# A change to a kernel

A Trainium2 kernel in raw Bass. Each change is traced through the code before it is run; then its result is given, and at the end why.

## The inputs

From the reference program:

~~~python
D_MODEL = 2048
BATCH = 1
SEQ = 256
DEPTH = 1
ALPHA = (2.0 * DEPTH) ** 0.25
BETA = (8.0 * DEPTH) ** -0.25
LN_EPS = 1e-5
RMS_EPS = 1e-5
SSD_D_INNER = 2 * D_MODEL
SSD_HEAD_DIM = 64
SSD_N_HEADS = SSD_D_INNER // SSD_HEAD_DIM
SSD_N_GROUPS = 8
SSD_HEADS_PER_GROUP = SSD_N_HEADS // SSD_N_GROUPS
SSD_D_STATE = 128
SSD_CONV_W = 4
SSD_CONV_DIM = SSD_D_INNER + 2 * SSD_N_GROUPS * SSD_D_STATE
SSD_CHUNK = 128
GLA_N_HEADS = 4
GLA_D_KEY = D_MODEL // 2
GLA_D_VALUE = D_MODEL
GLA_HEAD_K = GLA_D_KEY // GLA_N_HEADS
GLA_HEAD_V = GLA_D_VALUE // GLA_N_HEADS
GLA_GATE_RANK = 16
GLA_GATE_NORMALIZER = 16.0
GLA_CHUNK = 64
D_FF = 4 * D_MODEL
IN_SPLIT_SIZES = (SSD_D_INNER, SSD_CONV_DIM, SSD_N_HEADS, GLA_D_KEY, GLA_D_KEY, GLA_D_VALUE, GLA_D_VALUE, GLA_GATE_RANK, D_MODEL, D_MODEL)
D_IN_PROJ = SSD_D_INNER + SSD_CONV_DIM + SSD_N_HEADS + 2 * GLA_D_KEY + 2 * GLA_D_VALUE + GLA_GATE_RANK + 2 * D_MODEL
_first_inputs = first_inputs
DEPTH_2 = 2
GRID_W = 64
def setup_inputs(seed=0):
    out = dict(first_inputs(seed))
    for name, value in second_inputs(seed + 1).items():
        if name != "x":
            out[name + "_2"] = value
    return out
def setup_inputs(seed=0):
    import zlib
    import numpy as np
    out = dict(_drawn_inputs(seed))
    spreads = {}
    factors = {'norm_pre_2': 4.485,
     'norm_post_2': 6.879,
     'a_q_norm_2': 8.0,
     'a_k_norm_2': 8.0,
     'b_q_norm_2': 8.0,
     'b_kv_norm_2': 8.0,
     'c_rpb_2': 8.0}
    for name, (base, spread) in spreads.items():
        noise = np.random.default_rng([zlib.crc32(name.encode()), seed]).standard_normal(out[name].shape)
        drawn = base * np.exp(spread * noise) if base else spread * noise
        out[name] = __import__('jax').numpy.asarray(drawn.astype(out[name].dtype))
    for name, factor in factors.items():
        out[name] = (out[name] * factor).astype(out[name].dtype)
    return out
~~~

## The kernel

This version passes the check below. Parts that the changes do not touch are left out, as marked.

~~~python
from contextlib import ExitStack
import numpy as np
import concourse.bass as bass
import concourse.mybir as mybir
F32 = mybir.dt.float32
F32R = mybir.dt.float32r
ALU = mybir.AluOpType
ACT = mybir.ActivationFunctionType
AX = mybir.AxisListType.X
P = 128
S = 256
NT = S // P
# ... lines 13 to 20 left out
DRAIN, STORE = 3, 5
LEAD = 6
SSD_FIRST, SSD_PACE = 54, 26
GLA_PACE = 26
LOWER_FIRST = 8
SSD_IN = 2 * D
SSD_G, SSD_HG, SSD_P, SSD_N = 8, 8, 64, 128
SSD_H = SSD_G * SSD_HG
# ... lines 29 to 34 left out
GLA_H, GLA_K, GLA_V, GLA_C, GLA_R = 4, 256, 512, 64, 16
# ... lines 36 to 40 left out
COL_DT = COL_XBC + SSD_IN + 2 * SSD_G * SSD_N
COL_Q = COL_DT + SSD_H
COL_K = COL_Q + GLA_H * GLA_K
COL_V = COL_K + GLA_H * GLA_K
# ... lines 45 to 74 left out
CH = SSD_HG * SSD_P
HB = SSD_HG // 2
DEC_PARTS = tuple((t, hb) for t in range(NT) for hb in range(2))
SSD_UPPER = 4
# ... lines 79 to 87 left out
SSD_STEP = {"load": 0, "u": 3, "taps": (4, 6, 10, 12), "second": 2, "fourth": 9, "dec": 6, "cb": 8, "z": 12, "x": 14, "y": 18, "off": 21, "out": 25}
# ... lines 89 to 91 left out
GLA_STEP = {"gk": 0, "qk": 3, "cs": 8, "att": 13, "o": 17, "out": 20}
# ... lines 93 to 109 left out
    def __init__(self, nc, ctx, name, values, engines="pe act dve"):
# ... lines 111 to 113 left out
class Block:
    def __init__(self, number, first, weight, x0, kts, n, kind, info, every):
        self.number, self.first, self.weight, self.x0, self.kts, self.n = number, first, weight, x0, kts, n
        self.kind, self.info, self.every = kind, info, every
# ... lines 118 to 120 left out
        self.last = first + self.pieces - 1
        self.order, self.tiles = list(range(self.pieces)), None
        self.before, self.ends, self.flush = [], False, False
# ... lines 124 to 128 left out
    def drain_at(self):
        return min(DRAIN, self.pieces - 1)
# ... lines 131 to 133 left out
def in_turn(blocks):
# ... lines 135 to 138 left out
    last = None
    for b in blocks:
        for q in range(b.pieces):
            name = b.halved.get(q)
            if group and name != last:
                close()
            last = name
# ... lines 146 to 178 left out
def turned_store(dma, to, tile, signal):
    for b in range(S // SQUARE):
        t, part = b * SQUARE // P, slice(b * SQUARE % P, b * SQUARE % P + SQUARE)
        dma(to[:, :, b, :].rearrange("m p f -> p m f"),
            tile[part, t, :].rearrange("p (m f) -> p m f", f=SQUARE)).then_inc(*signal())
# ... lines 184 to 195 left out
def schedule(i):
    blocks, sides = [], []
    def block(weight, x0, kts, n, kind, *info, every=2):
        first = blocks[-1].last + 1 if blocks else 0
        blocks.append(Block(len(blocks), first, weight, x0, kts, n, kind, info, every))
        return blocks[-1]
    def beside(b, name, *info, at=None):
        sides.append((b.first + (b.every - 1 if at is None else at), name, info))
    def edge_of(n, last):
        left = HALVED
        for b in reversed(last):
# ... lines 207 to 211 left out
        sides.append((b.last if b is last[-1] else last[-1].last, "edge", (n,)))
        if n < 3:
            last[-1].turns[last[-1].pieces - 1, 1] = (n, 0)
# ... lines 215 to 217 left out
        for m, at in enumerate(((0, 0), (2, 0), (3, 0), (1, 1), (3, 1), (5, 0), (4, 1))):
            b.turns[at] = (n, m + 1)
    w_in = i["w_in"][0]
    def into(col, every=1):
        return block(weight_at(w_in, col, BLK), 0, KT, BLK, "dram", "proj", col, every=every)
    w_dt, w_gk = weight_at(w_in, COL_DT, SSD_H), weight_at(w_in, COL_GK, GLA_R)
    into(COL_BC).before = [("start",)]
    block(lambda q: w_dt(q) + w_gk(q), 0, KT, SSD_H + GLA_R, "shared_in")
    beside(into(COL_BC + BLK), "shared", at=0)
    for j in range(2, 2 * SSD_G * SSD_N // BLK):
        into(COL_BC + j * BLK)
    for g in range(SSD_G):
# ... lines 230 to 236 left out
    for g in range(SSD_G):
        sides.append((SSD_FIRST + g * SSD_PACE, "ssd", (g,)))
    at = SSD_FIRST + SSD_G * SSD_PACE
    sides.append((at, "gla_begin", ()))
    for h in range(GLA_H):
        sides.append((at + 6 + h * GLA_PACE, "gla", (h,)))
    beside(blocks[-1], "lower", at=0)
# ... lines 244 to 248 left out
    beside(b, "heads_o", at=0)
# ... lines 250 to 275 left out
    for l in range(LAYERS):
        w_in2 = i["w_in_2"][l]
        def into2(col):
            return block(weight_at(w_in2, col, BLK), 0, KT, BLK, "dram", "proj2", col, l, every=1)
# ... lines 280 to 284 left out
        def up_q(col, n):
            block(weight_at(i["b_w_uq_2"][l], col, n), KT + 8, B_QL // P, n, "dram", "latent", col, l, every=1)
        def up_kv(col):
            block(weight_at(i["b_w_ukv_2"][l], col, BLK), KT + 12, B_KVL // P, BLK, "dram", "latent",
# ... lines 289 to 300 left out
        sides.append((begin + 2 * KT // QK + DRAIN, "latents", (l,)))
# ... lines 302 to 314 left out
        edge_of(2 + l, blocks[-2:])
    blocks[-1].ends = True
    sides.sort(key=lambda one: one[0])
    return blocks, sides
def emit(nc, ctx, values, i, out):
    tallies = []
    def tally(name, step=1):
        tallies.append(Tally(nc, ctx, name, values, step))
        return tallies[-1]
    def stage(name, engines="pe act dve"):
# ... lines 325 to 331 left out
    def scratch(name, shape):
        return nc.dram_tensor(name, shape, F32, kind="Internal").ap()
# ... lines 334 to 339 left out
    arena = sb("arena", [P, 14080])
# ... lines 341 to 344 left out
        def __init__(self, at=0):
# ... lines 346 to 356 left out
    before_proj = scratch("proj", [CONV_W - 1 + S, N_IN])
    dram = {
        "proj": before_proj[CONV_W - 1:, :],
# ... lines 360 to 363 left out
    proj, proj2 = rows(dram["proj"]), rows(dram["proj2"])
    gated = rows(scratch("gated", [S, D]))
    heads_y = turned_scratch("heads_y", SSD_G - SSD_UPPER)
    heads_o = turned_scratch("heads_o", GLA_H)
    hidden_by_feature = [turned_scratch(f"hidden{f}", NB - 1) for f in range(FF // D)]
    by_feature = {("proj", COL_BC + j * BLK): None for j in range(2 * SSD_G * SSD_N // BLK)}
    by_feature.update({("proj", COL_Q + j * BLK): None for j in range(2 * GLA_H * GLA_K // BLK)})
    by_feature.update({("proj2", col): None for col in (C2_Q, C2_K)})
    by_feature = {at: turned_scratch(f"{at[0]}_{at[1]}", 1)[0] for at in by_feature}
    skew = scratch("skew", [C_H * DR, GRID, P])
    decays = scratch("decays", [NT * SSD_H, P])
    blocks, sides = schedule(i)
    places = [(b, q) for b in blocks for q in range(b.pieces)]
    landed = [tally(f"raw{n}_landed", 16) for n in range(RAW_RING)]
    split_hi = tally("split_hi")
    split_lo = tally("split_lo")
    summed = tally("summed")
    drain_act = tally("drain_act")
    drain_dve = tally("drain_dve")
    stored = [tally(f"stored{n}", 16) for n in range(2)]
    branch_out = [tally(f"branch{n}_out", 16) for n in range(2)]
    load = [tally(f"load{n}", 16) for n in range(4)]
    half_in = [tally(f"half{n}_in", 16) for n in range(2)]
    gate_in = tally("gate_in", 16)
    hidden_out = [tally(f"hidden{n}_out", 16) for n in range(2)]
    hidden_in = [tally(f"hidden{n}_in", 16) for n in range(2)]
    total_in = tally("total_in", 16)
    columns_in = tally("columns_in", 16)
    bias_in = tally("bias_in", 16)
    post_in = [tally(f"post{j}_in", 16) for j in range(NB)]
    xr_in = [tally(f"xr{j}_in", 16) for j in range(NB)]
    ident_in = tally("ident_in", 16)
    first_in = [tally(f"first{p}_in", 16) for p in range(FINE)]
    second_in = [tally(f"second{p}_in", 16) for p in range(FINE)]
    zeros_out = tally("zeros_out", 16)
    taps_in = [tally(f"taps{n}_in", 16) for n in range(TAP_RING)]
# ... lines 400 to 405 stand in the diff
    shared = stage("shared", "pe act dve pool")
    ssd = stage("ssd")
    turned = stage("turned")
    gla = stage("gla")
    merge = stage("merge")
    total_up = stage("total", "act dve")
    edge = stage("edge")
    tail = tally("tail")
    hidden = stage("hidden", "pe act dve")
    unit = stage("unit")
    post = stage("post", "act dve")
    def both_landed(b):
        return [sent_off(c) for n in range(2) for c in [last_store(b, n)] if c is not None]
    def sent_off(c):
        return (branch_out if c.kind == "ssd_branch" else stored)[c.half][c.number]
    def last_store(b, half):
        done = [c for c in blocks[:b.number + 1] if c.half == half and c.kind in ("dram", "shared_in", "ssd_branch")]
        return done[-1] if done else None
    def store_before(b):
        return last_store(blocks[b.number - 1], b.half) if b.number else None
    def drained_by(b):
        if b.kind == "shared_in":
            return drain_act[b.number]
        return drain_dve[b.number] if b.own is None else edge.dve["sum", b.own, b.info[1], NT - 1]
    start_of = {}
    for b in blocks:
        start_of.setdefault((b.kind, *b.info), b)
    room = Room()
    xin = room(KT, S)
    room = Room()
# ... lines 436 to 450 left out
    xt = room(NT, CH)
# ... lines 452 to 463 left out
    gkw = room(GLA_H, GLA_K)
    g_q, g_k, g_v, g_g = room(GLA_K // P, S), room(GLA_K // P, S), room(NT, GLA_V), room(NT, GLA_V)
    gk = room(NT, GLA_K)
    dk, last = room(2, 2 * NT), room(2, 2 * NT)
# ... lines 468 to 475 left out
    g_o = room(NT, GLA_V)
# ... lines 477 to 540 left out
    def tensor():
# ... lines 542 to 566 left out
        def ssd_shared():
            yield 5
            pe.wait_ge(*ident_in[()])
            pe.wait_ge(*drain_act[start_of["shared_in",].number])
# ... lines 571 to 588 left out
        def ssd_group(g):
            yield SSD_STEP["cb"]
# ... lines 591 to 599 left out
            yield SSD_STEP["y"]
# ... lines 601 to 612 left out
            if g < SSD_UPPER:
                yield SSD_STEP["out"]
                pe.wait_ge(*ssd.dve["out", g])
                for t in range(NT):
                    turn(5 + t, xt[:, t, :]).then_inc(*ssd.pe("out", g, t))
        def gla_head(h):
            yield GLA_STEP["gk"]
            if h == 0:
                pe.wait_ge(*load[2]["low"])
                pe.wait_ge(*ssd.dve["out", SSD_G - 1])
# ... lines 623 to 629 left out
            yield GLA_STEP["cs"]
# ... lines 631 to 636 left out
            yield GLA_STEP["att"]
# ... lines 638 to 653 left out
            yield GLA_STEP["o"]
# ... lines 655 to 685 left out
        def attend(key, at, q_of, k_of, value, probs, pt, gate, rotated=None):
# ... lines 687 to 758 left out
        stages = {"start": at_start, "shared": ssd_shared, "ssd": ssd_group, "lower": nothing,
                  "gla_begin": nothing, "gla": gla_head, "heads_o": nothing, "sum_begins": nothing, "norm_weights": nothing,
                  "edge": nothing, "skew": nothing, "latents": latents, "grouped": grouped,
                  "latent_unit": latent_unit, "neighbour": neighbour, "post_begins": nothing, "hidden": nothing}
        def result(b):
            if b.kind == "gla_branch":
# ... lines 765 to 770 left out
            if b.kind == "hidden" and b.info[1] == NB - 1:
# ... lines 772 to 776 left out
        def factor_ready(b, q, ts):
# ... lines 778 to 783 left out
            if b.kind == "sum" and b.info[1] == 0 and q % 2 == 0:
# ... lines 785 to 793 left out
            if b.kind == "ssd_branch" and b.info[0] == 0:
# ... lines 795 to 799 left out
            if b.kind == "gla_branch" and b.info[0] == 0 and q % 2 == 0:
                pe.wait_ge(*merge.dve["o_lo", 2 * k + 1])
            if b.kind == "dram" and b.info[0] == "latent" and b.info[1] in (0, 2 * BLK) and q == 0:
                pe.wait_ge(*unit.dve["latent_lo", b.info[2], 1 if b.info[1] else 0, 1])
        def stream():
            beside = Beside(stages, sides)
            for b, q, ts in in_turn(blocks):
# ... lines 807 to 811 left out
                if q == 0 and ts[0] == 0:
# ... lines 813 to 815 left out
                    if b.number >= 2:
                        pe.wait_ge(*drained_by(blocks[b.number - 2]))
                if b.kind == "shared_in":
# ... lines 819 to 841 left out
                if b.number and q == b.drain_at and not (blocks[b.number - 1].flush or blocks[b.number - 1].own is not None):
                    result(blocks[b.number - 1])
# ... lines 844 to 850 left out
    def scalar():
        act = nc.scalar
        A = act.activation
        def convert(p):
            b, q = places[p]
# ... lines 856 to 890 left out
        def ssd_shared():
# ... lines 892 to 910 left out
            act.dma_start(decays, flat(t_b)).then_inc(*side_out("decays"))
        def ssd_group(g):
            if g == 0:
                all_stored(start_of["dram", "proj", COL_XBC])
                act.wait_ge(*side_out["decays"])
            else:
                all_stored(start_of["dram", "proj", COL_XBC + g * BLK])
                act.wait_ge(*ssd.pe["off", g - 1])
                act.wait_ge(*ssd.dve["squares", g - 1, 0])
            for c in range(CONV_T):
                block, at = divmod((c * SSD_G + g) * P, BLK)
                act.dma_start(uin[:, c:c + 1, :], turned_rows(by_feature["proj", COL_BC + block * BLK])[
# ... lines 923 to 934 left out
            yield SSD_STEP["second"]
            taps(1)
            yield SSD_STEP["u"]
# ... lines 938 to 945 left out
            yield SSD_STEP["dec"]
            act.wait_ge(*load[2]["ssd", g])
            act.wait_ge(*ssd.dve["gt", g])
            for t in range(NT):
                yield SSD_STEP["dec"] + t
# ... lines 951 to 956 left out
                    act.wait_ge(*ssd.act["lag", g, t, hb])
                    A(some, some, ACT.Exp, scale=-1.0).then_inc(*ssd.act("dec", g, t, hb))
            act.wait_ge(*ssd.dve["tap", g, 0])
            taps(2)
            yield SSD_STEP["cb"]
            act.wait_ge(*ssd.pe["cb", g])
            act.wait_ge(*ssd.dve["cbm", g])
            A(cross, bank[4][:, S:S + P], ACT.Copy).then_inc(*ssd.act("cross", g))
            yield SSD_STEP["fourth"]
            act.wait_ge(*ssd.dve["tap", g, 1])
            taps(3)
            yield SSD_STEP["z"]
            all_stored(start_of["dram", "proj", COL_Z + g * BLK])
            if g:
                act.wait_ge(*ssd.dve["out", g - 1])
            act.dma_start(z, proj[:, :, COL_Z + g * CH:COL_Z + (g + 1) * CH]).then_inc(*load[1]("ssd", g))
            act.dma_start(nw, row_of(i["ssd_norm_w"][0][g * CH:(g + 1) * CH], CH)).then_inc(*load[1]("ssd", g))
            yield SSD_STEP["x"]
            act.wait_ge(*ssd.dve["tap", g, CONV_W - 1])
            for t in range(NT):
                A(xt[:, t, :], xt[:, t, :], ACT.Silu).then_inc(*ssd.act("xt", g, t))
            yield SSD_STEP["y"]
            act.wait_ge(*load[1]["ssd", g])
            for t in range(NT):
                A(z[:, t, :], z[:, t, :], ACT.Silu).then_inc(*ssd.act("z", g, t))
            yield SSD_STEP["off"]
            root_of(ssd, (g,), flat(ysum))
            yield SSD_STEP["out"]
            if g < SSD_UPPER:
# ... lines 986 to 998 stand in the diff
            all_stored(start_of["dram", "proj", COL_GATE])
            gate_of(s_gate, s_grow, 0, 0)
            end = start_of["ssd_branch", 0].first
            for n in range(4):
                for t in range(NT):
                    yield LOWER_FIRST + 3 * n + t
                    m = 2 * n + t
                    act.wait_ge(*turned.dve["turned", m])
                    if t == 0:
                        act.wait_ge(*summed[end - KT // QK + 2 * n + 1])
                    high(7, 4 * n, t).then_inc(*turned.act("hi", m))
                if n + 2 < 4:
                    act.wait_ge(*turned.dve["turned", 2 * n + 1])
                    fetch(n + 2)
# ... lines 1013 to 1019 stand in the diff
            for to, name in ((tri64, "causal64"), (most, "most64"), (least, "least64")):
                act.dma_start(to, i[name]).then_inc(*load[2]("low"))
            act.dma_start(gkw[0:GLA_R, :, :].rearrange("p h k -> p (h k)"), i["gla_gk_w"][0]).then_inc(*load[2]("low"))
            act.dma_start(gkw[GLA_R:GLA_R + 1, :, :].rearrange("p h k -> p (h k)"), i["gla_gk_b"]).then_inc(
                *load[2]("low"))
            act.dma_start(gnw, row_of(i["gla_norm_w"][0], GLA_V)).then_inc(*load[2]("low"))
            yield
        def gla_head(h):
            if h:
                act.wait_ge(*gla.dve["out", h - 1])
                act.wait_ge(*gla.pe["o", h - 1, NT - 1])
            all_stored(start_of["dram", "proj", COL_G])
            for to, at, n in ((g_q, COL_Q, GLA_K), (g_k, COL_K, GLA_K)):
                block, c = divmod(h * n, BLK)
                act.dma_start(to, turned_rows(by_feature["proj", at + block * BLK])[:, c // P:(c + n) // P, :]).then_inc(
                    *load[3]("gla", h))
            act.dma_start(g_v, proj[:, :, COL_V + h * GLA_V:COL_V + (h + 1) * GLA_V]).then_inc(*load[0]("gla", h))
            yield GLA_STEP["gk"]
            act.wait_ge(*gla.dve["abs", h])
            A(flat(e2), flat(e2), ACT.Exp, scale=-1.0).then_inc(*gla.act("exp", h))
            act.wait_ge(*gla.dve["u", h])
            A(flat(gk), flat(e3), ACT.Ln).then_inc(*gla.act("ln", h))
            act.wait_ge(*gla.act.now)
            A(flat(e1), flat(gk), ACT.Exp, scale=-1.0).then_inc(*gla.act("inverse", h))
            yield GLA_STEP["qk"] + 1
            all_stored(start_of["dram", "proj", COL_G + h * BLK])
            act.dma_start(g_g, proj[:, :, COL_G + h * GLA_V:COL_G + (h + 1) * GLA_V]).then_inc(*load[1]("gla", h))
            yield GLA_STEP["cs"]
            act.wait_ge(*gla.dve["last", h])
            A(flat(e1), bank[4][:, :], ACT.Exp).then_inc(*gla.act("e1", h))
            A(flat(e2), bank[4][:, :], ACT.Exp, scale=-1.0).then_inc(*gla.act("e2", h))
            for c in (0, 2, 1):
                for kk in range(2):
                    at = slice(kk * S + c * GLA_C, kk * S + (c + 1) * GLA_C)
                    op = A(flat(e3)[:, at], bank[4][:, at], ACT.Exp, scale=-1.0, bias=last[:, kk, c:c + 1])
                op.then_inc(*gla.act("left", h, (0, 2, 1).index(c)))
                if c == 0:
                    A(flat(dk), flat(last), ACT.Exp).then_inc(*gla.act("dk", h))
            yield GLA_STEP["att"]
            act.wait_ge(*gla.dve["att", h])
            A(att[0:GLA_C, 0:NT, GLA_C:P], bank[4][0:GLA_C, 0:S].rearrange("p (t n) -> p t n", t=NT)[:, :, GLA_C:P],
              ACT.Copy).then_inc(*gla.act("inner", h))
            A(att[:, NT, :], bank[4][:, 2 * P:3 * P], ACT.Copy).then_inc(*gla.act("cross", h))
            yield GLA_STEP["att"] + 1
            act.wait_ge(*load[1]["gla", h])
            for t in range(NT):
                A(g_g[:, t, :], g_g[:, t, :], ACT.Silu).then_inc(*gla.act("g", h, t))
            yield GLA_STEP["o"]
            for t in range(NT):
                act.wait_ge(*gla.pe["o", h, t])
                A(flat(e2), bank[5 + t][:, :], ACT.Square, accum_out=osum[:, t, :]).then_inc(*gla.act("squares", h, t))
                act.wait_ge(*gla.act.now)
            yield GLA_STEP["o"] + 1
# ... lines 1073 to 1081 stand in the diff
                act.dma_start(o_in[:, n, :, :], turned_rows(heads_o[n])).then_inc(*load[n]("heads_o", n))
            begin = start_of["ssd_branch", NB - 1].first
            for n in range(NB):
                for t in range(NT):
                    k = 2 * n + t
                    yield 3 + 3 * n + t
                    act.wait_ge(*merge.dve["o_turned", k])
                    act.wait_ge(*summed[begin + 2 * n + 1])
                    high(4 + k % 4, 4 * n, t).then_inc(*merge.act("o_hi", k))
        def gate_of(gate, grow, j, which):
            at = COL_GATE + which * D + j * BLK
            act.dma_start(gate, proj[:, :, at:at + BLK]).then_inc(*mix_in[which](j))
            act.dma_start(grow, row_of(i["gate_bias"][0, which][j * BLK:(j + 1) * BLK], BLK)).then_inc(
                *mix_in[which](j))
        def sigmoid(gate, which, j):
            for t in range(NT):
                act.wait_ge(*merge.dve["gate", which, j, t])
                A(gate[:, t, :], gate[:, t, :], ACT.Sigmoid).then_inc(*merge.act("gate", which, j, t))
        def others(j):
            if j:
                act.wait_ge(*merge.dve["merged", j - 1, NT - 1])
            all_stored(start_of["ssd_branch", j])
            act.dma_start(other, gated[:, :, j * BLK:(j + 1) * BLK]).then_inc(*other_in(j))
            gate_of(m_gate, m_grow, j, 1)
        def sum_begins(n):
            if n == 0:
                others(0)
                yield
                act.wait_ge(*merge.dve["o_turned", 7])
                for c in range(NB):
# ... lines 1112 to 1202 left out
        def make_skew(l):
# ... lines 1204 to 1209 left out
            act.dma_start(skew, wide(la.edge[0:C_H * DR, :].unsqueeze(1), [C_H * DR, GRID, P])).then_inc(
                *side_out("skew", l))
# ... lines 1212 to 1269 left out
        def fetch_gate(key, gate, col):
            all_stored(start_of["dram", "proj2", col // BLK * BLK if col < C2_CQ else col, key[0]])
            act.dma_start(gate, proj2[:, :, col:col + UW]).then_inc(*gate_in(*key))
        def grouped(l, u):
# ... lines 1274 to 1277 left out
            else:
                act.wait_ge(*unit.pe["latent", l, 0, NT - 1])
                act.wait_ge(*unit.dve["latent_lo", l, 0, NT - 1])
                act.wait_ge(*side_out["skew", l])
            at = C2_AQ + u * UW
            all_stored(start_of["dram", "proj2", C2_AK, l])
            all_stored(start_of["dram", "proj2", at, l])
# ... lines 1285 to 1300 left out
        def latent_unit(l):
# ... lines 1302 to 1304 left out
            lat = rows(dram["latent"])
            for n in range(4):
                all_stored(start_of["dram", "latent", n * BLK, l])
# ... lines 1308 to 1318 left out
        def neighbour(l):
# ... lines 1320 to 1322 left out
            for to, at in ((nu.q, C2_Q), (nu.k, C2_K)):
                all_stored(start_of["dram", "proj2", at, l])
                act.dma_start(to, turned_rows(by_feature["proj2", at])).then_inc(*load[3]("unit", *key))
            all_stored(start_of["dram", "proj2", C2_V, l])
# ... lines 1327 to 1344 left out
        stages = {"start": at_start, "shared": ssd_shared, "ssd": ssd_group, "lower": turned_lower,
                  "gla_begin": gla_begin, "gla": gla_head, "heads_o": turn_heads_o, "sum_begins": sum_begins, "norm_weights": norm_weights,
                  "edge": edge_stage, "skew": make_skew, "latents": latents, "grouped": grouped,
                  "latent_unit": latent_unit, "neighbour": neighbour, "post_begins": post_begins, "hidden": hidden_turned}
        def scaled(b):
            if b.kind == "latent_in" or b.info[0] == "proj2":
# ... lines 1351 to 1353 left out
        def result(b):
            before = store_before(b)
            if b.kind == "shared_in":
                act.wait_ge(*summed[b.last])
# ... lines 1358 to 1360 left out
            if b.kind == "dram":
                act.wait_ge(*summed[b.last])
                if before:
                    act.wait_ge(*sent_off(before))
                    if before.kind == "shared_in":
# ... lines 1366 to 1368 left out
            if b.kind == "latent_in":
                n, l = b.info
                act.wait_ge(*summed[b.last])
# ... lines 1372 to 1375 left out
            if b.kind == "ssd_branch":
                h = b.info[0]
                sigmoid(s_gate, 0, h)
            if b.kind == "gla_branch":
# ... lines 1380 to 1388 left out
            if b.kind == "hidden" and b.info[1] == NB - 1:
# ... lines 1390 to 1401 left out
        def store(b):
            if b.kind == "ssd_branch":
# ... lines 1404 to 1409 left out
        def stream():
            beside = Beside(stages, sides)
            for b in blocks:
# ... lines 1413 to 1415 left out
                for q in range(b.pieces):
# ... lines 1417 to 1419 left out
                    if p + AHEAD < len(places):
                        convert(p + AHEAD)
                    if b.kind == "sum" and b.info[0][0] == "rest" and b.info[1] == 2 + q:
                        squares_of(blocks[b.number - 2])
                    if b.number and q == b.drain_at and not (blocks[b.number - 1].flush or blocks[b.number - 1].own is not None):
                        result(blocks[b.number - 1])
                    if b.number and q == b.store_at and not (blocks[b.number - 1].flush or blocks[b.number - 1].own is not None):
                        store(blocks[b.number - 1])
# ... lines 1428 to 1435 left out
        for t in branch_out + [side_out]:
            act.wait_ge(*t.now)
    def vector():
        dve = nc.vector
        TT, STT, TS = dve.tensor_tensor, dve.scalar_tensor_tensor, dve.tensor_scalar
        def convert(p):
            b, q = places[p]
# ... lines 1443 to 1508 left out
            dve.wait_ge(*shared.act["left"])
            TT(tab[:, DW, :], tab[:, DT, :], alog, ALU.mult).then_inc(*shared.dve("dw"))
        def ssd_group(g):
            if g == 0:
                dve.memset(ut[:, :, 0:CONV_W - 1], 0.0).then_inc(*ssd.dve("zeros"))
                dve.wait_ge(*shared.dve["dw"])
                dve.wait_ge(*shared.act["left"])
            else:
                dve.wait_ge(*ssd.pe["off", g - 1])
                dve.wait_ge(*ssd.dve.now)
                dve.wait_ge(*ssd.act["root", g - 1])
                dve.wait_ge(*ssd.act["dec", g - 1, NT - 1, 1])
            dve.tensor_copy(gt, tab[:, :, g * SSD_HG:(g + 1) * SSD_HG]).then_inc(*ssd.dve("gt", g))
            def conv(tiles):
                for c in tiles:
                    dve.wait_ge(*ssd.act["first", g, c])
                for w in range(1, CONV_W):
                    for c in tiles:
                        if w > 1:
                            dve.wait_ge(*ssd.dve["conv", g, w - 1, c])
                        STT(cv[:, c, :], ut[:, c, w:w + S], cw[:, c, w:w + 1], cv[:, c, :], ALU.mult,
                            ALU.add).then_inc(*ssd.dve("conv", g, w, c))
            def tap(w):
                slot = w % TAP_RING
                u, by = tap_u[:, slot, :, :], wide(tap_w[:, slot, :].unsqueeze(1), [P, NT, CH])
                dve.wait_ge(*taps_in[slot][g, w])
                if w:
                    TT(u, u, by, ALU.mult).then_inc(*ssd.dve("product", g, w))
                    dve.wait_ge(*ssd.dve["product", g, w])
                    dve.wait_ge(*ssd.dve["tap", g, w - 1])
# ... lines 1539 to 1545 stand in the diff
                dve.wait_ge(*ssd.dve["product", g, 0])
                TT(xt, xt, wide(tap_b.unsqueeze(1), [P, NT, CH]), ALU.add).then_inc(*ssd.dve("tap", g, 0))
            yield SSD_STEP["u"] - 1
            dve.wait_ge(*load[3]["ssd", g])
            if g == 0:
                dve.wait_ge(*ssd.dve["zeros"])
            else:
                dve.wait_ge(*ssd.pe["off", g - 1])
            for c in range(CONV_T):
                op = turn(ut[:, c, CONV_W - 1:], uin[:, c, :])
            op.then_inc(*ssd.dve("u", g))
            yield SSD_STEP["u"]
            conv(range(CONV_T))
            for w in (0, 1):
                yield SSD_STEP["taps"][w]
                tap(w)
            yield SSD_STEP["cb"]
            dve.wait_ge(*ssd.pe["cb", g])
            for t in range(NT):
                op = TT(cbm[:, t, :], bank[4][:, t * P:(t + 1) * P], tri, ALU.mult)
            op.then_inc(*ssd.dve("cbm", g))
            dve.wait_ge(*ssd.dve.now)
            for t, hb in DEC_PARTS:
                some = dec[:, t, hb * HB:(hb + 1) * HB, :]
                dve.wait_ge(*ssd.act["dec", g, t, hb])
                TT(some, some, wide(cbm[:, t, :].unsqueeze(1), [P, HB, P]), ALU.mult).then_inc(
                    *ssd.dve("dec", g, t, hb))
            for w in (2, 3):
                yield SSD_STEP["taps"][w]
                tap(w)
            yield SSD_STEP["x"]
            for t in range(NT):
                dve.wait_ge(*ssd.act["xt", g, t])
                TT(by_head(xdt[:, t, :]), by_head(xt[:, t, :]),
                   wide(gt[:, DT + t, :].unsqueeze(2), [P, SSD_HG, SSD_P]), ALU.mult)
            TT(by_head(xw), by_head(xt[:, 0, :]), wide(gt[:, DW, :].unsqueeze(2), [P, SSD_HG, SSD_P]),
               ALU.mult).then_inc(*ssd.dve("xw", g))
            def skip(t):
                yt = xt[:, t, :]
# ... lines 1585 to 1591 left out
            def gated_squares(t):
                yt = xt[:, t, :]
# ... lines 1594 to 1599 left out
            yield SSD_STEP["y"]
            skip(0)
            gated_squares(0)
            yield SSD_STEP["y"] + 1
            skip(1)
            yield SSD_STEP["off"]
# ... lines 1606 to 1608 left out
            dve.wait_ge(*ssd.dve.now)
            TT(xt[:, 1, :], xt[:, 1, :], yo, ALU.add).then_inc(*ssd.dve("both", g))
            dve.wait_ge(*ssd.dve.now)
            gated_squares(1)
            dve.wait_ge(*ssd.dve.now)
            root_of(ssd, (g,), flat(ysum), flat(ysum), CH, 1e-5)
            yield SSD_STEP["off"] + 1
            dve.wait_ge(*ssd.act["root", g])
            dve.wait_ge(*load[1]["ssd", g])
            for t in range(NT):
                op = STT(xt[:, t, :], xt[:, t, :], ysum[:, t, :], nw, ALU.mult, ALU.mult)
            op.then_inc(*ssd.dve("out", g))
            if g < SSD_UPPER:
                yield SSD_STEP["out"]
                for t in range(NT):
                    dve.wait_ge(*ssd.act["hi", g, t])
                    lower(5 + t, KT + 4 * g, t).then_inc(*ssd.dve("lo", g, t))
        def turned_lower():
            for n in range(4):
                for t in range(NT):
                    yield LOWER_FIRST + 3 * n + t - 1
                    m = 2 * n + t
                    dve.wait_ge(*half_in[n % 2][n])
                    if m:
                        dve.wait_ge(*turned.dve["lo", m - 1])
                    turn(by_tile(bank[7]), halves[n % 2][:, :, tokens(t)]).then_inc(*turned.dve("turned", m))
                    yield LOWER_FIRST + 3 * n + t
                    dve.wait_ge(*turned.act["hi", m])
                    lower(7, 4 * n, t).then_inc(*turned.dve("lo", m))
# ... lines 1638 to 1644 stand in the diff
        def gla_head(h):
            yield GLA_STEP["gk"]
            dve.wait_ge(*gla.pe["gk", h])
            if h:
                dve.wait_ge(*gla.act["squares", h - 1, NT - 1])
                dve.wait_ge(*gla.dve.now)
            else:
                dve.wait_ge(*ssd.dve["out", SSD_G - 1])
            x = bank[4][:, :]
            dve.tensor_copy(flat(e1), x).then_inc(*gla.dve("raw", h))
            dve.wait_ge(*gla.dve.now)
            STT(flat(e2), flat(e1), -1.0, flat(e1), ALU.mult, ALU.max).then_inc(*gla.dve("abs", h))
            dve.wait_ge(*gla.act["exp", h])
            TS(flat(e3), flat(e2), 1.0, None, ALU.add).then_inc(*gla.dve("u", h))
            dve.wait_ge(*gla.dve.now)
            STT(flat(e2), flat(e3), -1.0, flat(e2), ALU.add, ALU.subtract).then_inc(*gla.dve("rest", h))
            yield GLA_STEP["gk"] + 1
            dve.wait_ge(*gla.act["inverse", h])
            dve.wait_ge(*gla.dve.now)
            TT(flat(e2), flat(e2), flat(e1), ALU.mult).then_inc(*gla.dve("correction", h))
            dve.wait_ge(*gla.dve.now)
            TT(flat(gk), flat(gk), flat(e2), ALU.subtract).then_inc(*gla.dve("log", h))
            dve.wait_ge(*gla.dve.now)
            STT(flat(gk), x, 0.0, flat(gk), ALU.min, ALU.subtract).then_inc(*gla.dve("gk", h))
            yield GLA_STEP["qk"]
            dve.wait_ge(*load[3]["gla", h])
            if h:
                dve.wait_ge(*gla.pe["o", h - 1, NT - 1])
                dve.wait_ge(*gla.dve["normed", h - 1, NT - 1])
                dve.wait_ge(*gla.act["squares", h - 1, NT - 1])
            else:
                dve.wait_ge(*ssd.pe["off", SSD_G - 1])
            for to, source, name in ((bank[5], g_q, "q"), (bank[6], g_k, "k")):
                turn(to[:, :], flat(source)).then_inc(*gla.dve("turned_" + name, h))
            yield GLA_STEP["cs"]
# ... lines 1680 to 1682 left out
            dve.tensor_copy(last, ends).then_inc(*gla.dve("last", h))
            by_kk = lambda a: a.rearrange("p (k n) -> p k n", k=2)
            q, k = by_kk(bank[5][:, :]), by_kk(bank[6][:, :])
            dve.wait_ge(*gla.act["e1", h])
            STT(g_qt[:, :, 0:S], q, GLA_K ** -0.5, by_kk(flat(e1)), ALU.mult, ALU.mult).then_inc(*gla.dve("q", h))
            dve.wait_ge(*gla.act["e2", h])
            TT(g_kt, k, by_kk(flat(e2)), ALU.mult).then_inc(*gla.dve("k", h))
            yield GLA_STEP["cs"] + 1
            for n, (c, to) in enumerate(((0, g_kd[:, :, 0:GLA_C]), (2, g_kd[:, :, GLA_C:P]), (1, g_k2[:, :, GLA_C:P]))):
                dve.wait_ge(*gla.act["left", h, n])
                TT(to, k[:, :, tok_of(c)], by_kk(flat(e3))[:, :, tok_of(c)], ALU.mult).then_inc(
                    *gla.dve("kd", h, n))
            dve.wait_ge(*gla.act["dk", h])
            dve.wait_ge(*gla.dve.now)
            for kk in range(2):
                TS(g_qt[:, kk, S:S + GLA_C], g_qt[:, kk, tok_of(3)], dk[:, kk, 2:3], None, ALU.mult)
                op = TS(g_k2[:, kk, 0:GLA_C], g_kd[:, kk, 0:GLA_C], dk[:, kk, 1:2], None, ALU.mult)
            op.then_inc(*gla.dve("k2", h))
            yield GLA_STEP["att"]
            dve.wait_ge(*gla.pe["att", h])
            dve.wait_ge(*gla.dve["zeros"])
            for half in range(2):
                part = part_of(half)
                inner = att[part, 0:NT, part]
                TT(inner, bank[4][part, 0:NT * P].rearrange("p (t n) -> p t n", t=NT)[:, :, part],
                   wide(most[part, :].unsqueeze(1), [GLA_C, NT, GLA_C]), ALU.min).then_inc(*gla.dve("most", h, half))
                dve.wait_ge(*gla.dve.now)
                TT(inner, inner, wide(least[part, :].unsqueeze(1), [GLA_C, NT, GLA_C]), ALU.max).then_inc(
                    *gla.dve("att", h))
            yield GLA_STEP["o"]
            dve.wait_ge(*gla.act["squares", h, NT - 1])
            root_of(gla, (h,), flat(osum), flat(osum), GLA_V, 1e-5)
# ... lines 1715 to 1721 stand in the diff
                dve.wait_ge(*gla.act["g", h, t])
                dve.wait_ge(*gla.dve.now)
                op = TT(g_o[:, t, :], g_o[:, t, :], g_g[:, t, :], ALU.mult)
            op.then_inc(*gla.dve("out", h))
        def turn_heads_o():
            for n in range(NB):
                for t in range(NT):
                    k = 2 * n + t
                    yield 2 + 3 * n + t
                    dve.wait_ge(*load[n]["heads_o", n])
                    dve.wait_ge(*gla.dve["normed", GLA_H - 1, NT - 1])
                    if k >= 4:
                        dve.wait_ge(*merge.dve["o_lo", k - 4])
                    if k == 0:
                        dve.wait_ge(*gla.pe["o", GLA_H - 1, NT - 1])
                    turn(by_tile(bank[4 + k % 4]), o_in[:, n, :, tokens(t)]).then_inc(*merge.dve("o_turned", k))
                    yield 3 + 3 * n + t
                    dve.wait_ge(*merge.act["o_hi", k])
                    lower(4 + k % 4, 4 * n, t).then_inc(*merge.dve("o_lo", k))
        def sigmoid(gate, grow, which, j):
            dve.wait_ge(*mix_in[which][j])
            for t in range(NT):
                TT(gate[:, t, :], gate[:, t, :], grow, ALU.add).then_inc(*merge.dve("gate", which, j, t))
        def edge_stage(n):
            ends = [b for b in blocks if b.own == n]
            def taken(b, t):
                j = b.info[1]
                dve.wait_ge(*(summed[b.last] if t else tail[b.number]))
                dve.wait_ge(*drain_dve.now)
# ... lines 1751 to 2053 left out
        stages = {"start": at_start, "shared": ssd_shared, "ssd": ssd_group, "lower": turned_lower,
                  "gla_begin": gla_begin, "gla": gla_head, "heads_o": turn_heads_o, "sum_begins": nothing, "norm_weights": nothing,
                  "edge": edge_stage, "skew": make_skew, "latents": latents, "grouped": grouped,
                  "latent_unit": latent_unit, "neighbour": neighbour, "post_begins": nothing, "hidden": hidden_turned}
        def out_of_bank(b, to, sums):
            if b.kind == "latent_in" or b.info[0] == "proj2":
# ... lines 2060 to 2062 left out
        def result(b):
            before = store_before(b)
            dve.wait_ge(*summed[b.last])
            if b.kind == "shared_in":
                return
            if b.kind == "dram":
# ... lines 2069 to 2073 left out
            if b.kind == "latent_in":
# ... lines 2075 to 2080 left out
            if b.kind == "ssd_branch":
# ... lines 2082 to 2089 left out
            if b.kind == "gla_branch":
# ... lines 2091 to 2106 left out
            if b.kind == "hidden":
# ... lines 2108 to 2121 left out
            if b.kind == "sum":
# ... lines 2123 to 2145 left out
        def stream():
            beside = Beside(stages, sides)
            for b in blocks:
# ... lines 2149 to 2151 left out
                for q in range(b.pieces):
# ... lines 2153 to 2155 left out
                    if p + AHEAD < len(places):
                        convert(p + AHEAD)
                    if b.number and q == b.drain_at and not (blocks[b.number - 1].flush or blocks[b.number - 1].own is not None):
                        result(blocks[b.number - 1])
# ... lines 2160 to 2165 left out
    def gpsimd():
# ... lines 2167 to 2176 left out
        def sends(some):
            for b in some:
                pool.wait_ge(*drain_act[b.number])
                if b.kind == "shared_in":
                    pool.dma_start(dram["shared"], drained[0:b.n, b.half, 0, 0:S]).then_inc(*stored[b.half](b.number))
                    continue
                pool.wait_ge(*drain_dve[b.number])
                if b.info[:2] in by_feature:
                    turned_store(pool.dma_start, by_feature[b.info[:2]], drained[:, b.half, :, :],
                                 lambda: stored[b.half](b.number))
                    continue
                to = rows(dram[b.info[0]])[:, :, b.info[1]:b.info[1] + b.n]
                pool.dma_start(to, drained[:, b.half, :, 0:b.n]).then_inc(*stored[b.half](b.number))
        def biases(l):
            pool.wait_ge(*unit.pe["turned_out", l, "b", 0, NT - 1])
            pool.wait_ge(*unit.dve["out_lo", l, "b", 0, NT - 1])
            pool.wait_ge(*side_out["skew", l])
            pool.dma_start(nu.mask, rows(i["window"])).then_inc(*bias_in(l))
            for r in range(ROWS):
                half = slice((r % 2) * GRID, (r % 2 + 1) * GRID)
                for hh in range(C_H):
                    pool.dma_start(nu.bias[half, r // 2, hh * S:(hh + 1) * S].rearrange("p (a b) -> p a b", a=ROWS),
                                   bass.AP(skew.tensor, (hh * DR + ROWS - 1 - r) * GRID * P + GRID - 1,
                                           [[P - 1, GRID], [GRID * P, ROWS], [1, GRID]])).then_inc(*bias_in(l))
        def residual(l):
            pool.wait_ge(*unit.pe["turned_out", l, "c", 0, NT - 1])
            pool.wait_ge(*unit.dve["out_lo", l, "c", 0, NT - 1])
            pool.wait_ge(*out_done[l, NT - 1])
            first = start_of["sum", ("rest", l), 0, True].first
            for at, j, weights in RESIDUAL[l]:
                pool.wait_ge(*summed[first + at])
                cols = slice(j * BLK, (j + 1) * BLK)
                if weights:
                    pool.dma_start(post_g[:, cols], row_of(i["norm_post_2"][l][cols], BLK)).then_inc(*post_in[j](l))
# ... lines 2211 to 2217 stand in the diff
                pool.wait_ge(*drain_dve[b.number])
                turned_store(pool.dma_start, hidden_by_feature[f][j], hid[:, b.half, :, :],
                             lambda: hidden_out[j % 2](f, j))
        for l in range(LAYERS):
            sends([b for b in sent if b.info[0] in ("proj2", "latent") and b.info[-1] == l])
            biases(l)
            residual(l)
        for t in stored:
            pool.wait_ge(*t.now)
    def sync():
        sp = nc.sync
        for p, (b, q) in enumerate(places):
            slot = p % RAW_RING
            if p >= RAW_RING:
                sp.wait_ge(*split_lo[p - RAW_RING])
            if b.number == 0:
                pair = slice(q * QK, (q + 1) * QK)
                sp.dma_start(xin[:, pair, :], i["x_t"][:, pair, :]).then_inc(*load[q % 4]("x", q))
            col = 0
            for part in b.weight(b.order[q]):
                if p < FINE:
                    sp.dma_start(raw[:, p, 0, :], part[:, 0, :]).then_inc(*first_in[p]())
                    sp.dma_start(raw[:, p, 1, :], part[:, 1, :]).then_inc(*second_in[p]())
                    continue
                width = part.shape[-1]
                sp.dma_start(raw[:, slot, 0:b.per, col:col + width], part).then_inc(*landed[slot](p))
                col += width
        for m in RESULT:
            c, t = CHUNKS[m]
            cols = slice(c * BLK, (c + 1) * BLK)
# ... lines 2248 to 2276 left out
def conv_layout(w, b):
    both = np.concatenate([w[0], b], axis=0)
    x, bc = both[:, :SSD_IN], both[:, SSD_IN:]
    x = x.reshape(CONV_W + 1, SSD_G, CH).transpose(1, 0, 2)
    bc = bc.reshape(CONV_W + 1, CONV_T, SSD_G, P).transpose(2, 3, 1, 0)
    return {"taps": np.ascontiguousarray(x),
            "conv": np.ascontiguousarray(bc.reshape(SSD_G, P, CONV_T * (CONV_W + 1)))}
def feature_layout(x):
    return np.ascontiguousarray(x.T.reshape(KT, P, S).transpose(1, 0, 2))
def build(shapes, out_shape):
    def one(nc, values):
        i = {n: nc.dram_tensor(f"in_{n}", s, F32, kind="ExternalInput").ap() for n, s in shapes.items()}
        out = nc.dram_tensor("out", out_shape, F32, kind="ExternalOutput").ap()
# ... lines 2290 to 2306 left out
~~~

## The check

Each version is built for the chip and then run in the instruction-level simulator with its race detector on. The run must end, and the outputs must be finite and agree with the reference within bounds. A version can fail by a data race, a semaphore race, a deadlock, NaN or inf, wrong values, a read of memory that it has not written, or a refusal by the build. The simulator fills memory that was never written with NaN and refuses most reads of bytes that still belong to an earlier tile.

## Change 1, to the kernel above

~~~diff
--- before.py
+++ after.py
@@ -400,6 +400,7 @@
     mix_in = [tally(f"mix{n}_in", 16) for n in range(2)]
     other_in = tally("other_in", 16)
     side_out = tally("side_out", 16)
+    heads_out = tally("heads_out", 16)
     out_done = tally("out_done", 16)
     result_out = tally("result_out", 16)
     start = stage("start", "act dve")
@@ -986,13 +987,10 @@
                 for t in range(NT):
                     act.wait_ge(*ssd.pe["out", g, t])
                     high(5 + t, KT + 4 * g, t).then_inc(*ssd.act("hi", g, t))
-            else:
-                act.wait_ge(*ssd.dve["out", g])
-                turned_store(act.dma_start, heads_y[g - SSD_UPPER], xt, lambda: side_out("heads_y", g))
         def turned_lower():
             def fetch(n):
                 act.dma_start(halves[n % 2], turned_rows(heads_y[n])).then_inc(*half_in[n % 2](n))
-            act.wait_ge(*side_out["heads_y", SSD_G - 1])
+            act.wait_ge(*heads_out["heads_y", SSD_G - 1])
             act.wait_ge(*ssd.pe["off", SSD_G - 1])
             fetch(0)
             fetch(1)
@@ -1013,7 +1011,7 @@
         def gla_begin():
             act.wait_ge(*ssd.dve["out", SSD_G - 1])
             act.wait_ge(*ssd.pe["off", SSD_G - 1])
-            act.wait_ge(*side_out["heads_y", SSD_G - 1])
+            act.wait_ge(*heads_out["heads_y", SSD_G - 1])
             act.wait_ge(*turned.dve["ones"])
             act.wait_ge(*stored[1][start_of["shared_in",].number])
             act.dma_start(lowt[0:GLA_R, :], dram["shared"][SSD_H:SSD_H + GLA_R, :]).then_inc(*load[2]("low"))
@@ -1073,9 +1071,8 @@
             root_of(gla, (h,), flat(osum))
             yield GLA_STEP["out"]
             act.wait_ge(*gla.dve["out", h])
-            turned_store(act.dma_start, heads_o[h], g_o, lambda: side_out("heads_o", h))
         def turn_heads_o():
-            act.wait_ge(*side_out["heads_o", GLA_H - 1])
+            act.wait_ge(*heads_out["heads_o", GLA_H - 1])
             act.wait_ge(*gla.dve["out", GLA_H - 1])
             act.wait_ge(*gla.pe["o", GLA_H - 1, NT - 1])
             for n in range(NB):
@@ -1539,7 +1536,7 @@
                     TT(xt, xt, u, ALU.add).then_inc(*ssd.dve("tap", g, w))
                     return
                 if g > SSD_UPPER:
-                    dve.wait_ge(*side_out["heads_y", g - 1])
+                    dve.wait_ge(*heads_out["heads_y", g - 1])
                 elif g:
                     dve.wait_ge(*ssd.pe["out", g - 1, NT - 1])
                 TT(xt, u, by, ALU.mult).then_inc(*ssd.dve("product", g, 0))
@@ -1638,7 +1635,7 @@
         def gla_begin():
             dve.wait_ge(*ssd.dve["out", SSD_G - 1])
             dve.wait_ge(*ssd.pe["off", SSD_G - 1])
-            dve.wait_ge(*side_out["heads_y", SSD_G - 1])
+            dve.wait_ge(*heads_out["heads_y", SSD_G - 1])
             dve.memset(lowt[0:GLA_R + 1, :], 1.0).then_inc(*turned.dve("ones"))
             dve.memset(att, 0.0).then_inc(*gla.dve("zeros"))
             yield
@@ -1715,7 +1712,7 @@
             yield GLA_STEP["o"] + 1
             dve.wait_ge(*gla.act["root", h])
             if h:
-                dve.wait_ge(*side_out["heads_o", h - 1])
+                dve.wait_ge(*heads_out["heads_o", h - 1])
             for t in range(NT):
                 STT(g_o[:, t, :], bank[5 + t][:, :], osum[:, t, :], gnw, ALU.mult, ALU.mult).then_inc(
                     *gla.dve("normed", h, t))
@@ -2211,7 +2208,22 @@
                 else:
                     pool.dma_start(xr[:, :, cols], rows(out[0])[:, :, cols]).then_inc(*xr_in[j](l))
         sent = [b for b in blocks if b.kind == "dram"]
-        sends([b for b in blocks if b.kind == "shared_in" or b.kind == "dram" and b.info[0] == "proj"])
+        of_input = [b for b in blocks if b.kind == "shared_in" or b.kind == "dram" and b.info[0] == "proj"]
+        sends_between = lambda a, z: sends([b for b in of_input if a <= b.last + 1 + DRAIN < z])
+        past = 0
+        for g in range(SSD_UPPER, SSD_G):
+            at = SSD_FIRST + g * SSD_PACE + SSD_STEP["out"]
+            sends_between(past, at)
+            past = at
+            pool.wait_ge(*ssd.dve["out", g])
+            turned_store(pool.dma_start, heads_y[g - SSD_UPPER], xt, lambda: heads_out("heads_y", g))
+        for h in range(GLA_H):
+            at = SSD_FIRST + SSD_G * SSD_PACE + 6 + h * GLA_PACE + GLA_STEP["out"]
+            sends_between(past, at)
+            past = at
+            pool.wait_ge(*gla.dve["normed", h, NT - 1])
+            turned_store(pool.dma_start, heads_o[h], g_o, lambda: heads_out("heads_o", h))
+        sends_between(past, len(places))
         for b in blocks:
             if b.kind == "hidden" and b.info[1] < NB - 1:
                 f, j = b.info
~~~

### Trace

1. The diff, hunk by hunk.
 - Hunk 1 adds a tally `heads_out`, step 16.
 - Hunk 2 drops the `else` branch in ACT's `ssd_group`, with its wait on `ssd.dve["out", g]` and its `turned_store` of `xt` to `heads_y`. The wait in `turned_lower` moves to `heads_out`.
 - Hunk 3 moves ACT's `gla_begin` wait to `heads_out`.
 - Hunk 4 drops ACT's store of `g_o` to `heads_o[h]` and keeps `act.wait_ge(*gla.dve["out", h])`. `turn_heads_o` now waits on `heads_out`.
 - Hunks 5, 6 and 7 rename three DVE waits: before `xt` is rewritten, in `gla_begin`, and before `g_o` is rewritten.
 - Hunk 8 makes Pool issue the eight turned stores, interleaved with `sends` of the input blocks. Its waits are `ssd.dve["out", g]` and `gla.dve["normed", h, NT - 1]`.

2. The semaphore name. Which increments reach `heads_out`? Only the two Pool loops: keys `("heads_y", g)` for g = 4..7, then `("heads_o", h)` for h = 0..3. Each store is a set of DMAs under one key, and the printed waits name the same keys. Could a later store's early engine increments meet a wait for an earlier one? The store of group 5 waits for `ssd.dve["out", 5]`, and DVE's work there follows `dve.wait_ge(*heads_out["heads_y", g - 1])` with g = 5, so store 4 has landed. The same holds for g = 6 and 7. Store `heads_o` 0 follows DVE's `gla_begin`, which waits on `heads_y` 7, and store h + 1 follows `normed` of h + 1, which is behind the wait on `heads_o` h. One store's key is in flight at a time. No stray increment is found.

3. ACT's printed closing waits are `branch_out + [side_out]`. Is `heads_out` left unwaited? ACT waits for the last key, `heads_o` 3, in `turn_heads_o`, so that closes.

4. The `xt` path. Pool waits `ssd.dve["out", g]`, the increment on the second `STT(xt[:, t, :], ...)` in `for t in range(NT): op = ...`. DVE is strict FIFO by the Trainium skill's TensorE page, and the increment is on the last of the two writes, the same wait that the removed ACT branch had. The next writer of `xt` is `TT(xt, u, by, ALU.mult)` at tap 0. For g = 5 it waits on `heads_out["heads_y", 4]`. For g = 4 it waits on `ssd.pe["out", 3, 1]`. After g = 7, `gla_begin` waits on `heads_y` 7 on both ACT and DVE. The reads of `xt` by DMA are fenced on both sides.

5. Can Pool's in-order waits lock up? With `SSD_FIRST` 54, pace 26 and step 25, the places are 183, 209, 235 and 261. For the GLA heads, 54 + 208 + 6 + 20 = 288, then 314, 340 and 366. Before waiting at 183, Pool has sent every input block with `last + 1 + DRAIN < 183`, that is every block drained by place 182. What does `ssd.dve["out", 4]` need? DVE emits it at step 22, place 180; ACT's root is at step 21, place 179; the z load is at step 12, place 170, behind `all_stored`. A block stored for that load must have been drained at or before its place, hence is below 183 and was already sent. Could ACT's `result` of a block drained at 181 or 182 wait on an unsent predecessor? Predecessors drained earlier are in the same sent set. A block drained exactly at 183 is sent after the store, but `out` 4 was already issued by then. For the heads, `out` is issued at step 18 and Pool's place is step 20. The last head ends at 366, followed by `sends_between(past, len(places))`. The ranges are contiguous, so each input block with a drain point before `len(places)` is sent once and in order. No cycle shows.

6. Legality. `turned_store` takes the issuing function as an argument. `pool.dma_start` is already used with it for `drained`. Both sides are F32, since `scratch` and the arena are F32 as printed, so no cast arises; the Trainium skill's DMA page lists plain DMAs from GpSimd as SWDGE, and the layout is the same as before.

7. The `g_o` path. Which wait guards Pool's read? `pool.wait_ge(*gla.dve["normed", h, NT - 1])`. The writers in DVE's `gla_head`, after step "o" + 1, run by hand for NT = 2:
 - t = 0: `STT(g_o[:, 0, :], ...)` increments `normed` h,0. DVE waits for `gla.act["g", h, 0]` and for its own count, then runs `TT(g_o[:, 0, :], g_o[:, 0, :], g_g[:, 0, :], ALU.mult)`, with no increment.
 - t = 1: `STT(g_o[:, 1, :], ...)` increments `normed` h,1. DVE waits for `g` h,1 and for its count, then runs `TT(g_o[:, 1, :], ...)`. This is the `op` that carries `gla.dve("out", h)`.

8. So is `normed` h,1 the last write of `g_o`? It is not. The gating multiply on `g_o[:, 1, :]` comes after it, and `dve.wait_ge(*gla.dve.now)` means that multiply starts only once `normed` h,1 has been counted. Pool is released by the same count. Pool's DMAs then read both halves of `g_o` while DVE reads and rewrites the half t = 1. `turned_store` walks both halves through `tile[part, t, :]`, so t = 1 is read.

9. Does anything else order those two? Pool has no wait on `gla.dve["out", h]`. The one `act.wait_ge(*gla.dve["out", h])` that remains is on ACT, which no longer issues the store and increments nothing for Pool between. Pool's preceding `sends` wait on `drain_act` and `drain_dve` of blocks drained before place 288 + 26h, two places past the DVE emission. Could such a drain on DVE come after the `TT` in queue order and cover it? For head 0 that needs an input block with a drain point after DVE's place 286 and before 288. The block list is partly left out, so this cannot be excluded for one head. It would have to hold for all four heads, at 286, 312, 338 and 364, and a block sent in an earlier range gives no cover. No printed line provides such an order.

10. The multiply at t = 0 is also without an increment, but `normed` h,1 is later on the strict FIFO queue, and DVE's `dve.wait_ge(*gla.dve.now)` before the t = 1 multiply does not cover it either. The finding rests on t = 1.

11. After the store, DVE's next `STT` into `g_o` for h + 1 waits on `heads_out["heads_o", h]`, which protects the next head only. The fault is within each head.

12. Weighing. Names, counts, `xt` and Pool's order close. The unordered DMA read of `g_o[:, 1, :]` against DVE's in-place gate multiply occurs for each of the four heads. Wrong values (ungated halves) may follow as well, but the detector should report the unordered pair at the first head where it arises. The forecast is a data race.

Verdict before the run: it fails with a data race (chance of passing: 4 in 100).

### Result

The version failed with a data race.

~~~text
RaceCondition: Single-core race (core 0)
READ(arena) without proper synchronization with prior op WRITE(arena) which is DVE instruction #729, but this READ is only synchronized with DVE instructions through #728. The current op is SDMA packets on SWDGE queue 0 (qPoolDynamic) engines 0,1,2,3,4,5,6,7,8,9,10,11,12,13,14,15 (#132 on engine 0).
Prior Instruction I-22820 : DVE TensorTensor wait:S[gla_dve]>=25 out=[dt.float32@arena_set+11520:[[14080, 128], [1, 512]]] in=[dt.float32@arena_set+11520:[[14080, 128], [1, 512]], dt.float32@arena_set+4608:[[14080, 128], [1, 512]]] op=AluOpType.mult  update:S[gla_dve]++1
Current Instruction I-26310 :  PL DMACopy out=[dt.float32@heads_o_set+128:[[256, 32], [8192, 16], [1, 32]]] in=[dt.float32@arena_set+11520:[[14080, 32], [32, 16], [1, 32]]] queue=qPoolDynamic mode=Copy oob_is_err=True cce_op=AluOpType.bypass single_packet=False ant_dge_precooked=False  update:S[heads_out]+=16
~~~

## Trying a fix

Steps 7 to 9 found this fault. The message's WRITE, DVE #729, is the `TT` on `g_o[:, 1, :]` at arena offset 11520, which increments `gla_dve`; the READ, I-26310, is Pool's DMA into `heads_o`, synchronized only through #728. Pool must wait for `gla.dve["out", h]`, which that `TT` increments.

~~~diff
--- before.py
+++ after.py
@@ -2222,5 +2222,5 @@
             sends_between(past, at)
             past = at
-            pool.wait_ge(*gla.dve["normed", h, NT - 1])
+            pool.wait_ge(*gla.dve["out", h])
             turned_store(pool.dma_start, heads_o[h], g_o, lambda: heads_out("heads_o", h))
         sends_between(past, len(places))
~~~

`gla.dve["out", h]` counts the last multiply on `g_o`, and the multiply at t = 0 precedes it in DVE's queue, so both halves are final before Pool reads. DVE reaches that increment at step 18, before Pool's place at step 20, and it needs no later Pool send, so no cycle appears. The remaining risk is a second fault hidden behind the first: a left-out reader relying on the old issuing order, or Pool's later order of sends. Chance of passing: 88 in 100.

The patched version passed the check.

The run confirms that the patched version passes the check; it was not run on a chip. The patch cures the fault: Pool's store of `g_o` now starts after the gate multiplies. It gives up only the start of the store during the last multiply, and Pool still issues all eight turned stores. ACT's leftover `act.wait_ge(*gla.dve["out", h])` guards no store of `g_o` any more and is harmless. No printed line shows another place to mend.

## Why change 1 failed

The rule, from the architecture page of the Trainium skill: engines synchronize only through semaphores, and unsynced access is a real hazard. Before the change, `act.wait_ge(*gla.dve["out", h])` stood on ACT, the engine that issued the store. A chip could store ungated or half-gated values. The DMA page's roughly 1 µs SWDGE first byte might hide it, but guarantees nothing; not run.

The trace in hindsight. Steps 7 and 8 decided it. Step 10 is false where it says the wait "does not cover it either": the t = 0 multiply precedes the `STT` that counts `normed` h,1, and that count is what DVE then waits for. Step 9 left open, on unprinted blocks, whether Pool's drain waits could cover head 0; the message settles that they did not. Step 5 rested partly on left-out block lines, and the patched version, which keeps the interleaved Pool stores, settles that they do not deadlock in the simulator. Step 6 calls the arena F32 "as printed", but its printed line names no dtype; the message supplies it. Step 12's wrong values were not run.

To carry over. When a store moves to another engine's queue, check that its new wait counts an increment that is ordered at or after the last write to the stored tile, not only that of an earlier write in the same loop.
